# A change to a kernel

A Trainium2 kernel in raw Bass. Each change is traced through the code before it is run; then its result is given, and at the end why.

## The inputs

From the reference program:

~~~python
D_MODEL = 1024
BATCH = 1
SEQ = 256
DEPTH = 2
DEC_BATCH = 8
DEC_SEQ = 1
PAST_LEN = 2048
PAGE_SIZE = 128
N_MIXERS = 2
N_RET_LAYERS = (DEPTH + 1) // 2
N_GLA_LAYERS = DEPTH // 2
RET_HEADS = 4
RET_DK = D_MODEL // RET_HEADS
RET_DV = 2 * RET_DK
RET_CHUNK = 64
ROPE_BASE = 10000.0
GLA_HEADS = 4
GLA_DK = D_MODEL // (2 * GLA_HEADS)
GLA_DV = D_MODEL // GLA_HEADS
GLA_RANK = 16
GLA_TAU = 16.0
GLA_CHUNK = 16
N_EXPERTS = 64
TOP_K = 8
N_GROUPS = 8
TOPK_GROUPS = 4
D_EXPERT = D_MODEL // 4
D_SHARED = D_EXPERT
ROUTED_SCALE = 2.5
MOE_BLOCK = 128
EPS = 1e-6
kernel_name = "hybrid_retnet_gla_moe_adaln_step"
_drawn_inputs = setup_inputs
def setup_inputs(seed: int = 0) -> dict:
    key = jax.random.key(seed)
    ks = iter(jax.random.split(key, 40))
    def nrm(shape, scale):
        return jax.random.normal(next(ks), shape, jnp.float32) * scale
    def gain(shape):
        return 1.0 + nrm(shape, 0.02)
    D = D_MODEL
    ret_w = 2 * RET_HEADS * RET_DK + 2 * RET_HEADS * RET_DV
    gla_w = 2 * GLA_HEADS * GLA_DK + 2 * GLA_HEADS * GLA_DV
    return {
        "x_prompt": nrm((BATCH, SEQ, D), 1.0),
        "x_sample": nrm((DEC_BATCH, DEC_SEQ, D), 1.0),
        "state_ret": nrm((N_RET_LAYERS, DEC_BATCH, RET_HEADS, RET_DK, RET_DV), 0.1),
        "state_gla": nrm((N_GLA_LAYERS, DEC_BATCH, GLA_HEADS, GLA_DK, GLA_DV), 0.1),
        "c_prompt": nrm((BATCH, D), 1.0),
        "c_sample": nrm((DEC_BATCH, D), 1.0),
        "ret_w_in": nrm((N_RET_LAYERS, D, ret_w), D ** -0.5),
        "ret_norm_g": gain((N_RET_LAYERS, RET_HEADS * RET_DV)),
        "ret_w_out": nrm((N_RET_LAYERS, RET_HEADS * RET_DV, D), (RET_HEADS * RET_DV) ** -0.5),
        "gla_w_in": nrm((N_GLA_LAYERS, D, gla_w), D ** -0.5),
        "gla_w_a1": nrm((N_GLA_LAYERS, D, GLA_RANK), D ** -0.5),
        "gla_w_a2": nrm((N_GLA_LAYERS, GLA_RANK, GLA_HEADS * GLA_DK), GLA_RANK ** -0.5),
        "gla_b_a": nrm((N_GLA_LAYERS, GLA_HEADS * GLA_DK), 0.1),
        "gla_norm_g": gain((N_GLA_LAYERS, GLA_HEADS * GLA_DV)),
        "gla_w_out": nrm((N_GLA_LAYERS, GLA_HEADS * GLA_DV, D), (GLA_HEADS * GLA_DV) ** -0.5),
        "ada_w": nrm((DEPTH, D, 6 * D), 0.5 * D ** -0.5),
        "ada_b": nrm((DEPTH, 6 * D), 0.02),
        "norm_mix_g": gain((DEPTH, D)),
        "norm_ffn_g": gain((DEPTH, D)),
        "moe_w_router": nrm((DEPTH, D, N_EXPERTS), D ** -0.5),
        "moe_router_bias": nrm((DEPTH, N_EXPERTS), 0.01),
        "moe_w_gate": nrm((DEPTH, N_EXPERTS, D, D_EXPERT), D ** -0.5),
        "moe_w_up": nrm((DEPTH, N_EXPERTS, D, D_EXPERT), D ** -0.5),
        "moe_w_down": nrm((DEPTH, N_EXPERTS, D_EXPERT, D), D_EXPERT ** -0.5),
        "sh_w_gate": nrm((DEPTH, D, D_SHARED), D ** -0.5),
        "sh_w_up": nrm((DEPTH, D, D_SHARED), D ** -0.5),
        "sh_w_down": nrm((DEPTH, D_SHARED, D), D_SHARED ** -0.5),
        "final_norm_g": gain((D,)),
    }
def setup_inputs(seed=0):
    import zlib
    import numpy as np
    out = dict(_drawn_inputs(seed))
    spreads = {}
    factors = {'ret_norm_g': 2.702, 'gla_norm_g': 5.946, 'final_norm_g': 3.088}
    for name, (base, spread) in spreads.items():
        noise = np.random.default_rng([zlib.crc32(name.encode()), seed]).standard_normal(out[name].shape)
        drawn = base * np.exp(spread * noise) if base else spread * noise
        out[name] = __import__('jax').numpy.asarray(drawn.astype(out[name].dtype))
    for name, factor in factors.items():
        out[name] = (out[name] * factor).astype(out[name].dtype)
    return out
~~~

## The kernel

This version passes the check below. Parts that the changes do not touch are left out, as marked.

~~~python
import concourse.bass as bass
import numpy as np
from concourse import mybir
from contextlib import ExitStack
F32 = mybir.dt.float32
BF16 = mybir.dt.bfloat16
I32 = mybir.dt.int32
ALU = mybir.AluOpType
ACT = mybir.ActivationFunctionType
AX = mybir.AxisListType
P = 128
D = 1024
# ... lines 13 to 21 left out
GH, GDK, GDV = 4, 128, 256
# ... lines 23 to 25 left out
DE = D // 4
FC = DE // P
# ... lines 28 to 30 left out
XPAIRS = (XB + 1) // 2
# ... lines 32 to 80 left out
class Chain:
    def __init__(self, sem):
        self.sem, self.n = sem, 0
    def link(self, eng, ins):
        self.n += 1
        ins.then_inc(self.sem, 1)
        eng.wait_ge(self.sem, self.n)
class Core:
    pass
def build(nc, inp, out):
    ctx = ExitStack()
    with ctx:
# ... lines 93 to 102 left out
        k.gathered = [[nc.alloc_semaphore(name=f"moe{layer}_{n}") for n in ("rows_gathered", "extra_rows_gathered")]
# ... lines 104 to 106 left out
        k.sem = lambda name: k.mine.append(nc.alloc_semaphore(name=name)) or k.mine[-1]
# ... lines 108 to 137 left out
        for n, (what, _) in enumerate(k.plan):
# ... lines 139 to 190 left out
FIRST = 2
# ... lines 192 to 212 left out
def setup(k):
    nc, inp = k.nc, k.inp
    s_tab, s_in, s_cond = k.sem("tables_loaded"), k.sem("inputs_loaded"), k.sem("cond_loaded")
    s_silu, s_tr, s_cp = k.sem("cond_silu"), k.sem("inputs_transposed"), k.sem("transposed_copied")
# ... lines 217 to 221 left out
    with nc.Block() as block:
        @block.sync
        def _(sp):
# ... lines 225 to 231 left out
            for name, rows in (("ada_b", 96), ("norm_mix_g", 16), ("norm_ffn_g", 16), ("ret_norm_g", 16),
# ... lines 233 to 236 left out
                sp.dma_start(vn[at % P:at % P + rows, at // P, :], src).then_inc(s_in, 16)
                at += rows
# ... lines 239 to 244 left out
        def _(pe):
# ... lines 246 to 252 left out
            for t, rows in ((0, 128), (1, 36)):
                mm = nc.tensor.transpose(k.ps[:, 1, t * P:t * P + rows], vn[0:rows, t, :], k.ident[0:rows, 0:rows])
# ... lines 255 to 268 left out
            nc.vector.tensor_copy(k.before16[:, :], k.const("before"))
# ... lines 270 to 286 left out
def cond_transpose(k, out, rows):
    for m in range(2):
        mm = k.nc.tensor.transpose(out[:, m * P:(m + 1) * P], rows[:, m * P:(m + 1) * P], k.ident)
    return mm
def cond_store(k, layer, group, src):
    mod = k.mod[:, layer].rearrange("p g c s -> p (g c) s")
    bias = k.ada_b[:, layer].rearrange("p g c -> p (g c)")
    to = bass.ds(group * 8, 8)
    src = src[:, 0:256].rearrange("p (m j s) -> p j m s", m=2, j=4)[:, :, :, 0:NCOND]
    return k.nc.vector.tensor_tensor(mod[:, to, :].rearrange("p (j m) s -> p j m s", m=2), src,
                                     bias[:, to].rearrange("p (j m) -> p j m", m=2).unsqueeze(3)
# ... lines 298 to 301 left out
def conditioning(k):
    nc = k.nc
    s_row, s_tr, s_out = (k.sem(f"mod_{n}") for n in ("rows_out", "transposed", "out"))
    rows = k.scratch[:, 6000:6000 + FIRST * 256].rearrange("p (g n) -> p g n", g=FIRST)
    groups = [k.places["ada"][4 * g:4 * g + 4] for g in range(FIRST)]
    with nc.Block() as block:
# ... lines 308 to 311 left out
        def _(pe):
# ... lines 313 to 316 left out
            for g in range(FIRST):
                pe.wait_ge(s_row, g + 1)
                cond_transpose(k, k.ps[:, 4 + g], rows[:, g]).then_inc(s_tr, 1)
        @block.scalar
        def _(act):
            for g in range(FIRST):
                for n in groups[g]:
                    wait_used(k, act, n)
                nc.scalar.copy(rows[:, g], k.ps[:, g, 0:256]).then_inc(s_row, 1)
# ... lines 326 to 332 left out
class Norm:
    def __init__(self, k, layer, which, sq, tmp, root):
# ... lines 335 to 337 left out
        self.s_sq, self.s_sum, self.s_ms, self.s_rt, self.s_prod, self.s_h, self.s_samples = (
            k.sem(f"norm{tag}_{n}") for n in ("squared", "summed", "meansq", "root", "scaled", "chunk", "samples"))
# ... lines 340 to 381 left out
def norm(k, layer, which, fetch=None, old=()):
# ... lines 383 to 388 left out
    s_new = k.sem(f"norm{layer}{which}_experts_added")
# ... lines 390 to 433 left out
def retention(k):
# ... lines 435 to 437 left out
    def area(cols):
        at[0] += cols
        assert at[0] <= k.size
        return sc[:, at[0] - cols:at[0]]
# ... lines 442 to 463 left out
    s_rot, s_vc = k.sem("ret_rotated"), k.sem("ret_values_copied")
    s_row, s_crt, s_mod = k.sem("mod_later_rows_out"), k.sem("mod_later_transposed"), k.sem("mod_later_out")
    loads = k.places["ret_in"]
    groups = [k.places["ada"][4 * g:4 * g + 4] for g in range(FIRST, DEPTH * 6)]
    with nc.Block() as block:
# ... lines 469 to 499 left out
        def _(v):
            for t in range(16):
# ... lines 502 to 511 left out
                for j, (a, b) in enumerate(((x1, cos), (x2, sin), (x1, sin), (x2, cos))):
                    ins = nc.vector.scalar_tensor_tensor(tmp[:, j], a, scale, b, ALU.mult, ALU.mult)
                ins.then_inc(s_rot, 1)
# ... lines 515 to 521 left out
        def _(act):
            for t in range(16):
                if t >= 8:
                    wait_used(k, act, loads[t])
                    for m in range(2):
                        ins = nc.scalar.copy(vo[:, 2 * (t - 8) + m], k.ps[:, 2 * (t % 2) + m, 0:T])
                    ins.then_inc(s_vc, 1)
                if t in AFTER:
# ... lines 530 to 534 left out
                    nc.scalar.copy(cond_rows[:, g % 2], k.ps[:, 4 + g % 2, 0:256]).then_inc(s_row, 1)
    tr, trs, s_at, s_o, s_st = (k.sem(f"ret_{n}") for n in ("tokens_first", "keys_first", "scores", "heads", "state"))
    c_v, c_k, c_at, c_o, c_st = (k.sem(f"ret_{n}") for n in (
        "values_out", "keys_out", "scores_out", "heads_out", "state_out"))
    s_v3 = k.sem("ret_sample_values_split")
    c_out = k.stored["ret_state_stored"]
    with nc.Block() as block:
# ... lines 542 to 592 left out
        def _(act):
            for h in range(RH):
# ... lines 595 to 597 left out
                for j in range(2):
                    nc.scalar.copy(vn[:, h % 2, j, :], k.ps[:, j, :])
                nc.scalar.copy(vs[0:COPIES, h * RDV:(h + 1) * RDV], k.ps[0:COPIES, 3, :]).then_inc(c_v, 1)
                act.wait_ge(s_o, h + 1)
                for c in range(2):
                    ins = nc.scalar.copy(vo[:, 4 * h + 2 * c:4 * h + 2 * c + 2, 0:TP],
                                         k.ps[:, 5 + c, :].rearrange("p (c t) -> p c t", c=2))
                ins.then_inc(c_o, 1)
        @block.vector
        def _(v):
# ... lines 608 to 610 left out
            for h in range(RH):
# ... lines 612 to 614 left out
                for j in range(2):
                    ins = nc.vector.tensor_scalar(kn[:, h % 2, j, :], k.ps[:, 2, j * TP:(j + 1) * TP],
                                                  k.const("kdec")[:, j * RH + h:j * RH + h + 1], None, ALU.mult)
                ins.then_inc(c_k, 1)
# ... lines 619 to 640 left out
    s_bc, s_out, s_new, s_q, s_sil, s_cm, s_or, s_ot = (k.sem(f"ret_sample_{n}") for n in (
        "values_spread", "outer", "state_new", "read", "gate_silu", "compacted", "rows_out", "rows_transposed"))
    s_ldb = [k.sem(f"ret_sample_state_loaded{b}") for b in range(8)]
# ... lines 644 to 738 left out
def project_heads(k, tag, o, per, heads, gain, gate, center, n_out, width, layer):
# ... lines 740 to 743 left out
    s_mu, s_cen, s_sq, s_ss, s_ms, s_rt, s_rs, s_sc, s_on, s_add = (k.sem(f"{tag}_norm_{n}") for n in (
        "sums", "centered", "squared", "square_sums", "meansq", "root", "reciprocal", "scaled", "gated",
        "residual_added"))
    s_half = k.sem(f"{tag}_first_half_projected")
# ... lines 748 to 754 left out
    bank = lambda n: 4 + n if n < 4 else n - 4
    with nc.Block() as block:
# ... lines 757 to 763 left out
        def _(pe):
# ... lines 765 to 772 left out
            def product(n, c):
                w = slot(k, n_out + n // per_slot, width)
                m = n % per_slot
                mm = nc.tensor.matmul(k.ps[:, bank(n), 0:T], w[:, c, m * P:(m + 1) * P], o[:, c, :], start=(c == 0),
# ... lines 777 to 818 left out
        def _(v):
# ... lines 820 to 847 left out
            for n in range(outs):
# ... lines 849 to 852 left out
                add_gated(k, v, n, k.ps[:, bank(n), :], k.mod[:, layer, 2], small).then_inc(s_add, 1)
# ... lines 854 to 856 left out
def gla(k):
# ... lines 858 to 860 left out
    def area(cols):
        at[0] += cols
        assert at[0] <= k.size
        return sc[:, at[0] - cols:at[0]]
# ... lines 865 to 893 left out
    s_w, s_low, s_lowc, s_z, s_zc, s_qk, s_abs, s_exp, s_ln, s_cum, s_edge = (k.sem(f"gla_{n}") for n in (
# ... lines 895 to 900 left out
    with nc.Block() as block:
# ... lines 902 to 929 left out
        def _(act):
            act.wait_ge(s_low, 1)
            nc.scalar.copy(low, k.ps[0:RANK, 4, 0:T]).then_inc(s_lowc, 1)
# ... lines 933 to 936 left out
            for t in range(8):
                wait_used(k, act, n_in + t)
                for m in range(2):
                    n = 2 * t + m
                    src = k.ps[:, 2 * (t % 2) + m, 0:T]
                    if t < 2:
                        ins = nc.scalar.activation(q[:, n], src, ACT.Copy, scale=GDK ** -0.5)
                    elif t < 4:
                        ins = nc.scalar.copy(kk[:, n - 4], src)
                    else:
                        ins = nc.scalar.copy(vo[:, n - 8], src)
                    ins.then_inc(s_qk, 1)
# ... lines 949 to 959 left out
        def _(v):
            link = lambda ins: k.dve.link(v, ins)
# ... lines 962 to 976 left out
    tv, s_f, s_e, s_kt, s_a, s_s1, s_o, s_s2 = (k.sem(f"gla_{n}") for n in (
        "tokens_first", "factors", "decayed", "keys_first", "scores", "state_mid", "heads", "state_last"))
    c_v, c_k, c_a, c_s1, c_o, c_s2 = (k.sem(f"gla_{n}") for n in (
        "values_out", "keys_out", "scores_out", "state_mid_out", "heads_out", "state_out"))
    s_v3 = k.sem("gla_sample_values_split")
    c_out = k.stored["gla_state_stored"]
    with nc.Block() as block:
# ... lines 984 to 1025 left out
        def _(act):
# ... lines 1027 to 1040 left out
            for h in range(GH):
# ... lines 1042 to 1046 left out
                nc.scalar.copy(vn.rearrange("p j n -> p (j n)"), k.ps[:, 0, :])
                nc.scalar.copy(vs[0:COPIES, h * GDV:(h + 1) * GDV], k.ps[0:COPIES, 1, 0:GDV]).then_inc(c_v, 1)
                act.wait_ge(s_o, h + 1)
                nc.scalar.copy(vo[:, 2 * h:2 * h + 2, 0:TP], k.ps[:, 6, :].rearrange("p (c t) -> p c t", c=2))\
# ... lines 1051 to 1090 left out
    s_bc, s_out, s_new, s_q, s_sil, s_cm, s_or, s_ot = (k.sem(f"gla_sample_{n}") for n in (
        "values_spread", "outer", "state_new", "read", "gate_silu", "compacted", "rows_out", "rows_transposed"))
    s_ldb = [k.sem(f"gla_sample_state_loaded{b}") for b in range(2)]
# ... lines 1094 to 1182 left out
def final(k):
    nc, out = k.nc, k.out
    norm(k, DEPTH, 0)
    s_tr, s_cp, s_st = k.sem("y_token_major"), k.sem("y_copied"), k.sem("y_stored")
# ... lines 1187 to 1208 left out
def experts(k, layer):
# ... lines 1210 to 1212 left out
    def area(cols):
        at[0] += cols
        assert at[0] <= k.size, at[0]
        return sc[:, at[0] - cols:at[0]]
    tag = f"moe{layer}"
    PAIRS = EPI // 2
# ... lines 1219 to 1222 left out
    eye_w = area(PAIRS * TT * EW // 2).bitcast(BF16).rearrange("p (b t n) -> p b t n", b=PAIRS, t=TT)
    slot_token = area(PAIRS * T // 2).bitcast(BF16).rearrange("p (b t) -> p b t", b=PAIRS)
    sh_silu = sc[:, at[0]:at[0] + FC * T].rearrange("p (m t) -> p m t", m=FC)
    sh_hid = sc[:, at[0] + FC * T:at[0] + 2 * FC * T].rearrange("p (m t) -> p m t", m=FC)
    silu = area(PAIRS * DE).rearrange("p (b f) -> p b f", b=PAIRS)
    hid = area(PAIRS * DE).rearrange("p (b f) -> p b f", b=PAIRS)
    hid_t = area(PAIRS * DE).rearrange("p (b m s) -> p b m s", b=PAIRS, m=FC)
    row_area = area(PAIRS * 3 * D // 2)
    row_parts = row_area.bitcast(BF16).rearrange("p (b s d) -> p b s d", b=PAIRS, s=3)
    token_rows = row_area.rearrange("p (t d) -> p t d", t=TT)
    rest = area(2 * 512).rearrange("p (b n) -> p b n", b=2)
    acc = area(DC * T).rearrange("p (c t) -> p c t", c=DC)
    w_parts = area(TT * NE * 3 // 2).bitcast(BF16).rearrange("p (t e s) -> p t e s", t=TT, e=NE)
    own = area(PAIRS * TT * 6).rearrange("p (b t n) -> p b t n", b=PAIRS, t=TT)
    slot_weight = area(PAIRS)
    rows_at = area(PAIRS).bitcast(I32)
    wr = area(DC * NE).rearrange("p (c e) -> p c e", c=DC)
    bias = area(NE)
    score_t = area(T)[0:NE, :]
    def grid():
        return area(TT * NE).rearrange("p (t e) -> p t e", t=TT)
    score, biased, left, open_left, weight, w_rest, key = (grid() for _ in range(7))
    chosen = area(TT * NE // 2).bitcast(BF16).rearrange("p (t e) -> p t e", t=TT)
    picked, picked_key = (area(EPI * TT * NE).rearrange("p (b t e) -> p b t e", b=EPI, t=TT) for _ in range(2))
    w_picked = area(TT * NE * 3).rearrange("p (t e s) -> p t e s", t=TT, e=NE)
    best = area(TT * NG * 8).rearrange("p (t g n) -> p t g n", t=TT, g=NG)
    beats = area(TT * NG * NG).rearrange("p (t g n) -> p t g n", t=TT, g=NG)
    ties = w_rest.rearrange("p t (g n) -> p t g n", g=NG)
    gscore = area(TT * NG).rearrange("p (t g) -> p t g", t=TT)
    gmask = area(TT * NG).rearrange("p (t g) -> p t g", t=TT)
    top = area(TT * 8).rearrange("p (t n) -> p t n", t=TT)
# ... lines 1254 to 1257 left out
    extra = area(1 + XB).bitcast(I32)
# ... lines 1259 to 1272 left out
    s_w, s_log, s_sig, s_sc, s_rk, s_ch, s_nat, s_natc, s_kept = (k.sem(f"{tag}_{n}") for n in (
        "router_loaded", "logits", "scores", "scores_token_major", "ranks", "chosen", "token_major",
        "token_major_out", "rows_stored"))
    s_shs, s_shg, s_shh, s_shd, s_shx, s_eye, s_rkc, s_w0 = (k.sem(f"{tag}_{n}") for n in (
# ... lines 1277 to 1279 left out
    s_got, x_row = k.gathered[layer]
    (s_hot, s_idx, s_idxc, s_gat, g_even, g_odd, s_ht, s_htc, s_own, s_sil, s_hid, s_hidt, s_hidtc, s_dn,
     s_rhi, s_rest, s_mid, s_part, s_scat, s_add, s_count) = (k.sem(f"{tag}_{n}") for n in (
         "one_hot", "rows_listed", "rows_listed_out", "gathered", "gathered_out_even",
         "gathered_out_odd", "slots_first", "slots_first_out", "slot_weight", "silu", "hidden",
         "hidden_transposed", "hidden_transposed_out", "down", "row_high", "row_rest", "row_middle", "row_parts",
         "spread", "added", "extra_counted"))
    x_gu_load, x_dn_load = k.sem(f"{tag}_extra_gate_up_loaded"), k.sem(f"{tag}_extra_down_loaded")
    X_LOADS = [(0, 0), (1, 0), (0, 1), (1, 1), (2, 0), (2, 1)]
    KEPT = len(X_LOADS)
    x_slots = {load: (n_end + KEPT + i) % RING for i, load in enumerate(X_LOADS)}
    number = extra[0:1, 0:1]
    def place(kind, e):
        return n_moe + PLACE[(kind, e)]
    (x_hot, x_idx, x_idxc, x_gat, x_ht, x_got, x_tok, x_gu, x_sil, x_hid, x_hidt, x_hidtc, x_dn, x_hi,
     x_rest, x_part, x_scat, x_add, x_step, x_own, x_go) = (k.sem(f"{tag}_extra_{n}") for n in (
         "one_hot", "rows_listed", "rows_listed_out", "gathered", "slots_first", "gathered_out",
         "slots_first_out", "gate_up", "silu", "hidden", "hidden_transposed", "hidden_transposed_out", "down",
         "row_high", "row_rest", "row_parts", "spread", "added", "vector_step", "slot_weight", "listing_seen"))
    XSTEPS = 11
    def own_weights(p):
        return nc.vector.scalar_tensor_tensor(
            own[:, p], k.ps[:, 4 + p, 0:TT * EW].rearrange("p (t n) -> p t n", t=TT)[:, :, P:EW], 1.0,
            k.const("own").unsqueeze(1).to_broadcast([P, TT, 6]), ALU.mult, ALU.mult,
            accum_out=slot_weight[:, p:p + 1])
    def row_numbers(pairs, bank=4):
        return nc.vector.tensor_scalar(rows_at[:, 0:pairs],
                                       k.ps[:, bank:bank + pairs, IDX:IDX + 1].rearrange("p b n -> p (b n)"),
                                       -1.0, float(ABSENT), ALU.mult, ALU.add)
    def fetch_rows(pool, p, sem):
        pool.indirect_dma_start(xtok[:, p, :], None, h_rows[:, :],
                                bass.IndirectOffsetOnAxis(ap=rows_at[:, p:p + 1], axis=0),
                                bounds_check=ABSENT - 1, oob_is_err=False).then_inc(sem, 16)
    def place_tokens(v, i):
        steps = [0]
        def link(ins):
            steps[0] += 1
            ins.then_inc(x_step, 1)
            v.wait_ge(x_step, XSTEPS * i + steps[0])
        some, some_key = picked[:, 0:2], picked_key[:, 0:2]
        keys = key.unsqueeze(1).to_broadcast([P, 2, TT, NE])
        bound = lambda a: a.unsqueeze(2).unsqueeze(3).to_broadcast([P, 2, TT, NE])
        nc.vector.tensor_tensor(some, keys, bound(low), ALU.is_ge)
        link(nc.vector.tensor_tensor(some_key, keys, bound(high), ALU.is_lt))
        link(nc.vector.tensor_tensor(some, some, some_key, ALU.mult))
        link(nc.vector.tensor_tensor(some_key, some, keys, ALU.mult))
        link(nc.vector.tensor_reduce(found[:, 0:2], some_key, AX.X, ALU.add))
        link(nc.vector.tensor_tensor(found[:, 0:2], found[:, 0:2], low.unsqueeze(2).to_broadcast([P, 2, TT]),
# ... lines 1328 to 1340 left out
    def expert_weight(name, e):
        w = inp[name][layer].rearrange("e " + rows_of(name).format("e p"), p=P)
        return w[bass.ds(e, 1)].rearrange("o p k n -> (o p) k n")
# ... lines 1344 to 1348 left out
    def block_expert(sp, at):
        return sp.value_load(extra[0:1, at:at + 1] if isinstance(at, int) else extra[0:1, bass.ds(at, 1)],
# ... lines 1351 to 1354 left out
    with nc.Block() as block:
# ... lines 1356 to 1377 left out
            with sp.If(sp.value_load(number, min_val=0, max_val=XPAIRS - 2) > 0):
                load_extra(sp, X_LOADS, pair_experts(sp, 0))
        @block.gpsimd
        def _(pool):
            nc.gpsimd.memset(xtok, 0.0).then_inc(s_eye, 1)
            for p in range(PAIRS):
                for t in range(2):
                    nc.gpsimd.tensor_copy(eye_w[:, p, t, 0:P], ident16).then_inc(s_eye, 1)
                nc.gpsimd.tensor_copy(eye_w[:, p, 2, P - NS:P], ident16[:, 0:NS]).then_inc(s_eye, 1)
            pool.wait_ge(s_eye, 1 + 3 * PAIRS)
            pool.wait_ge(s_kept, 16 * TT)
            for r in range(LAST + 1):
                pool.wait_ge(s_idxc, r + 1)
                if r:
                    pool.wait_ge(s_gat, 4 * r)
                for p in range(PAIRS):
                    fetch_rows(pool, p, s_got)
        def list_rows(pe, r, bank=4):
            pe.wait_ge(s_hot, r + 1)
            for p in range(PAIRS):
                for t in range(TT):
                    mm = nc.tensor.matmul(k.ps[:, bank + p, IDX:IDX + 1],
                                          hot[:, t, 2 * p:2 * p + 2, :].rearrange("p e s -> p (e s)"),
                                          k.row16[:, t:t + 1], start=(t == 0), stop=(t == TT - 1))
            mm.then_inc(s_idx, 1)
        def gather(pe, r):
            pe.wait_ge(s_got, 16 * PAIRS * (r + 1))
            for q in range(2 * PAIRS):
                p, b = divmod(q, 2)
                if q >= 2:
                    pe.wait_ge(g_odd if b else g_even, 2 * r + 1)
                for c in range(4):
                    d0 = (4 * b + c) * P
                    mm = nc.tensor.transpose(k.ps[:, b, c * P:(c + 1) * P], xtok[:, p, d0:d0 + P], ident)
                mm.then_inc(s_gat, 1)
# ... lines 1413 to 1419 left out
        def slots_first(pe):
            for p in range(PAIRS):
                mm = spread_slots(pe, p)
            mm.then_inc(s_ht, 1)
# ... lines 1424 to 1434 left out
        def pe_round(pe, r, first, last, lists):
            pe.wait_ge(g_even, 2 * r + 2)
            pe.wait_ge(g_odd, 2 * r + 2)
            for p in range(PAIRS):
                for e in (2 * p, 2 * p + 1):
                    for name in ("moe_w_gate", "moe_w_up"):
                        n = place(name, e)
                        pe.wait_ge(k.ring_full[n % RING], 16 * (r + n // RING + 1))
                for j, name in enumerate(("moe_w_gate", "moe_w_up")):
                    for c in range(DC):
                        for e in (2 * p, 2 * p + 1):
                            n, lo = place(name, e), CAP * (e % 2)
                            mm = nc.tensor.matmul(k.ps[lo:lo + CAP, 2 + p, j * DE:(j + 1) * DE],
                                                  xg[:, p, c, lo:lo + CAP], slot(k, n, DE)[:, c, :],
# ... lines 1449 to 1456 stand in the diff
            for p in range(PAIRS):
                pe.wait_ge(s_hid, PAIRS * r + p + 1)
                for m in range(FC):
                    mm = nc.tensor.transpose(k.ps[:, 6 + p, m * P:(m + 1) * P],
                                             hid[:, p, m * P:(m + 1) * P], ident)
                mm.then_inc(s_hidt, 1)
            if not last:
                if not first:
                    pe.wait_ge(s_add, DC * r + DC)
                gather(pe, r + 1)
                pe.wait_ge(s_htc, r + 1)
                slots_first(pe)
            for p in range(PAIRS):
# ... lines 1470 to 1473 left out
                for half in range(2):
                    if p:
                        pe.wait_ge(s_rest, 4 * r + 2 * (p - 1) + half + 1)
                    for m in range(FC):
                        for e in (2 * p, 2 * p + 1):
                            n, lo = place("moe_w_down", e), CAP * (e % 2)
                            mm = nc.tensor.matmul(k.ps[lo:lo + CAP, 6 + half, :], hid_t[:, p, m, lo:lo + CAP],
                                                  slot(k, n, D)[:, m, half * 512:(half + 1) * 512],
                                                  start=(m == 0), stop=(m == FC - 1))
                            if half == 1 and m == FC - 1:
                                mm.then_inc(k.ring_free[n % RING], 1)
                            elif half == 0 and m == FC - 1 and e % 2:
                                mm.then_inc(s_dn, 1)
            if lists:
                list_rows(pe, r + 2)
        @block.tensor
        def _(pe):
# ... lines 1491 to 1518 left out
            shared(0, 0, range(DC)).then_inc(s_shg, 1)
            token_major(2, *TOKENS[2])
            shared(0, 1, range(DC)).then_inc(k.ring_free[n_sh % RING], 1)
            pe.wait_ge(s_ch, 1)
            for u in range(TT + 1):
                for s in range(min(u + 1, TT)):
                    mm = nc.tensor.matmul(k.ps[:, 1, u * NE:(u + 1) * NE],
                                          k.ones16[:, :] if s != u else k.before16[:, :], chosen[:, s, :],
                                          start=(s == 0), stop=(s == min(u, TT - 1)))
            mm.then_inc(s_rk, 1)
            wait_slot(k, pe, n_sh + 1)
            shared(1, 0, range(DC))
# ... lines 1531 to 1551 stand in the diff
                pe_round(pe, r, False, False, True)
            pe_round(pe, ROUNDS - 1, False, False, False)
            pe_round(pe, LAST, False, True, False)
            spread(pe, LAST)
        def one_hot(v, r):
            nc.vector.tensor_tensor(hot, left[:, :, bass.ds(r * EPI, EPI)].unsqueeze(3).to_broadcast([P, TT, EPI, CAP]),
                                    slot_number.unsqueeze(1).unsqueeze(1).to_broadcast([P, TT, EPI, CAP]),
                                    ALU.is_equal).then_inc(s_hot, 1)
        def round_weights(src):
            return nc.vector.tensor_copy(eye_w[:, :, :, P:EW], src.rearrange("p t (b e) s -> p b t (e s)", b=PAIRS))
        def take(eng, r, b, copy, sem):
            for p in range(PAIRS):
                eng.wait_ge(s_gat, 4 * r + 2 * p + b + 1)
                copy(xg[:, p, 4 * b:4 * b + 4, :].rearrange("p c n -> p (c n)"), k.ps[:, b, :]).then_inc(sem, 1)
        def rows_done(eng, r, p, half):
            if half == 0:
                eng.wait_ge(s_dn, PAIRS * r + p + 1)
# ... lines 1569 to 1575 stand in the diff
                link(nc.vector.scalar_tensor_tensor(blocks, count, CAP * j + 0.5, blocks, ALU.is_gt, ALU.add))
            link(nc.vector.tensor_tensor_scan(ends, ones[:, 0:NE], blocks, 0.0, ALU.mult, ALU.add))
            link(nc.vector.tensor_tensor(shift, ends, blocks, ALU.subtract))
# ... lines 1579 to 1584 stand in the diff
            link(nc.vector.tensor_reduce(found[0:1, 0, 0:1], lookup[0:1, 1:XPAIRS], AX.X, ALU.add))
            link(nc.vector.tensor_copy(extra[0:1, 0:1], found[0:1, 0, 0:1]))
            crossed = compare[0:1, 0:8 * NE].rearrange("p (b e) -> p b e", b=8)
            for b in range(0, XB, 8):
                link(nc.vector.tensor_tensor(crossed, ends[0:1, :].unsqueeze(1).to_broadcast([1, 8, NE]),
                                             iota[0:1, b:b + 8].unsqueeze(2).to_broadcast([1, 8, NE]), ALU.is_le))
                link(nc.vector.tensor_reduce(lookup[0:1, b:b + 8], crossed, AX.X, ALU.add))
            link(nc.vector.tensor_scalar(lookup[0:1, 0:XB], lookup[0:1, 0:XB], NE - 1.0, None, ALU.min))
            link(nc.vector.tensor_copy(extra[0:1, 1:1 + XB], lookup[0:1, 0:XB]))
            nc.vector.memset(limits[:, 0:1], 1.0 + EPI * CAP)
            nc.vector.memset(limits[:, 1:3], 1.0 + (EPI + 1) * CAP)
            nc.vector.memset(limits[:, 3:4], 1.0 + (EPI + 2) * CAP).then_inc(s_count, 1)
        def place_first(v):
            link = lambda ins: k.dve.link(v, ins)
            nc.vector.tensor_scalar(block_low, iota[:, 0:EPI], float(CAP), 1.0, ALU.mult, ALU.add)
            nc.vector.tensor_scalar(block_high, iota[:, 1:1 + EPI], float(CAP), 1.0, ALU.mult, ALU.add)
            link(nc.vector.tensor_scalar(block_base, iota[:, 0:EPI], float(CAP), None, ALU.mult))
            keys = key.unsqueeze(1).to_broadcast([P, EPI, TT, NE])
            bound = lambda a: a.unsqueeze(2).unsqueeze(3).to_broadcast([P, EPI, TT, NE])
            nc.vector.tensor_tensor(picked, keys, bound(block_low), ALU.is_ge)
            link(nc.vector.tensor_tensor(picked_key, keys, bound(block_high), ALU.is_lt))
            link(nc.vector.tensor_tensor(picked, picked, picked_key, ALU.mult))
            link(nc.vector.tensor_tensor(picked_key, picked, keys, ALU.mult))
            link(nc.vector.tensor_reduce(found, picked_key, AX.X, ALU.add))
            nc.vector.tensor_tensor(x_found, found, block_base.unsqueeze(2).to_broadcast([P, EPI, TT]), ALU.subtract)
            for j in range(EPI):
                link(nc.vector.tensor_tensor(w_picked, w_parts,
                                             picked[:, j].unsqueeze(3).to_broadcast([P, TT, NE, 3]), ALU.mult))
                link(nc.vector.tensor_reduce(w_sum[:, j], w_picked.rearrange("p t e s -> p t s e"), AX.X, ALU.add))
            link(nc.vector.tensor_copy(x_w.rearrange("p t b s -> p b t s"), w_sum))
        @block.vector
        def _(v):
            link = lambda ins: k.dve.link(v, ins)
# ... lines 1618 to 1627 left out
            for t in range(TT):
                for g in range(NG):
                    ins = nc.vector.max(out=best[:, t, g, :], in_=biased[:, t, g * 8:(g + 1) * 8])
            link(ins)
# ... lines 1632 to 1646 left out
            for t in range(TT):
                ins = nc.vector.max(out=top[:, t, :], in_=biased[:, t, :])
            link(ins)
            for t in range(TT):
                ins = nc.vector.match_replace(out=open_left[:, t, :], in_to_replace=top[:, t, :],
                                              in_values=biased[:, t, :], imm_value=-3.0e38)
            link(ins)
            nc.vector.tensor_tensor(chosen[0:NS, 2, :], open_left[0:NS, 2, :], biased[0:NS, 2, :], ALU.not_equal)
            nc.vector.tensor_tensor(chosen[:, 0:2], open_left[:, 0:2], biased[:, 0:2], ALU.not_equal).then_inc(s_ch, 1)
            v.wait_ge(s_ch, 1)
            v.wait_ge(s_rk, 1)
            ranks = k.ps[:, 1, 0:TT * NE].rearrange("p (t e) -> p t e", t=TT)
            link(nc.vector.scalar_tensor_tensor(left, ranks, 1.0, chosen, ALU.add, ALU.mult))
            one_hot(v, 0)
            link(nc.vector.tensor_copy(count, k.ps[:, 1, TT * NE:(TT + 1) * NE]))
            nc.vector.tensor_copy(score[0:NS, 2, :], scores[0:NS, 2, :])
            nc.vector.tensor_copy(score[:, 0:2], scores[:, 0:2]).then_inc(s_rkc, 1)
            v.wait_ge(s_rkc, 1)
            link(nc.vector.tensor_tensor(weight, score, chosen, ALU.mult))
            link(nc.vector.tensor_reduce(total, weight, AX.X, ALU.add))
            v.wait_ge(s_idx, 1)
            row_numbers(PAIRS, bank=6).then_inc(s_idxc, 1)
            link(nc.vector.tensor_scalar(w_sum[:, 0, :, 0], k.const("valid"), -1.0, 1.0, ALU.mult, ALU.add))
            link(nc.vector.tensor_tensor(total, total, w_sum[:, 0, :, 0], ALU.add))
            link(nc.vector.reciprocal(total, total))
            link(nc.vector.tensor_tensor(weight, weight, total.unsqueeze(2).to_broadcast([P, TT, NE]), ALU.mult))
            link(nc.vector.tensor_scalar(weight, weight, SCALE, None, ALU.mult))
            link(nc.vector.tensor_copy(w_parts[:, :, :, 0], weight))
            link(nc.vector.tensor_tensor(w_rest, weight, w_parts[:, :, :, 0], ALU.subtract))
            link(nc.vector.tensor_copy(w_parts[:, :, :, 1], w_rest))
            link(nc.vector.tensor_tensor(w_parts[:, :, :, 2], w_rest, w_parts[:, :, :, 1], ALU.subtract))
            round_weights(w_parts[:, :, 0:EPI, :]).then_inc(s_w0, 1)
            wait_used(k, v, n_sh + 1)
            for m in range(FC):
                v.wait_ge(s_shs, m + 1)
                nc.vector.tensor_tensor(sh_hid[:, m], sh_silu[:, m], k.ps[:, 4 + m, 0:T], ALU.mult).then_inc(s_shh, 1)
            def add_spread(r):
                v.wait_ge(s_add, DC * (r + 1))
                for c in range(DC):
                    v.wait_ge(s_scat, DC * r + c + 1)
                    nc.vector.tensor_tensor(acc[:, c, :], acc[:, c, :], k.ps[:, c % 2, 0:T], ALU.add).then_inc(s_add, 1)
            def next_slots(r):
                v.wait_ge(s_ht, r)
# ... lines 1690 to 1696 stand in the diff
                for p in range(PAIRS):
                    own_weights(p).then_inc(s_own, 1)
                v.wait_ge(s_own, PAIRS * r + PAIRS)
                for p in range(PAIRS):
                    v.wait_ge(s_sil, PAIRS * r + p + 1)
                    nc.vector.scalar_tensor_tensor(hid[:, p, :], silu[:, p, :], slot_weight[:, p:p + 1],
                                                   k.ps[:, 2 + p, DE:2 * DE], ALU.mult, ALU.mult).then_inc(s_hid, 1)
                if not first:
                    add_spread(r - 1)
                if not last:
                    take(v, r + 1, 0, nc.vector.tensor_copy, g_even)
                if slots:
                    slots(r + 2)
                for q in range(2 * PAIRS):
# ... lines 1711 to 1713 left out
                    if not first or q >= 2:
                        v.wait_ge(s_part, 4 * r + q - 1)
                    nc.vector.tensor_tensor(rest[:, half], k.ps[:, 6 + half, :], row_parts[:, p, 0, cols],
                                            ALU.subtract).then_inc(s_rest, 1)
                    v.wait_ge(s_rest, 4 * r + q + 1)
                    nc.vector.tensor_copy(row_parts[:, p, 1, cols], rest[:, half]).then_inc(s_mid, 1)
                    v.wait_ge(s_mid, 4 * r + q + 1)
                    nc.vector.tensor_tensor(row_parts[:, p, 2, cols], rest[:, half], row_parts[:, p, 1, cols],
                                            ALU.subtract).then_inc(s_part, 1)
            def extra_slots(r):
                v.wait_ge(s_ht, r)
                round_weights(x_w)
                nc.vector.tensor_tensor(hot.rearrange("p t b s -> p b t s"),
                                        x_found.unsqueeze(3).to_broadcast([P, EPI, TT, CAP]),
# ... lines 1728 to 1738 stand in the diff
            round_(ROUNDS - 1, False, False, True, None)
            round_(LAST, False, True, False, None)
            add_spread(LAST)
        @block.scalar
        def _(act):
            def token_rows_out(t, n):
                act.wait_ge(s_nat, t + 1)
                nc.scalar.copy(token_rows[0:n, t, :].rearrange("p (k q) -> p k q", k=DC),
                               k.ps[0:n, 6:8, :].rearrange("p b (q k) -> p k (b q)", k=DC)).then_inc(s_natc, 1)
                act.wait_ge(s_natc, t + 1)
                if t < 2:
                    act.dma_start(h_rows[2 * NS + t * P:2 * NS + (t + 1) * P, :], token_rows[:, t, :])\
# ... lines 1751 to 1759 left out
            for m in range(FC):
# ... lines 1761 to 1767 left out
            def slots_out(r):
                act.wait_ge(s_own, PAIRS * r + PAIRS)
                nc.scalar.copy(slot_token[:, :, 0:TP].rearrange("p b (t n) -> p b t n", t=2),
                               k.ps[:, 4:6, 0:2 * EW].rearrange("p b (t n) -> p b t n", t=2)[:, :, :, 0:P])
                nc.scalar.copy(slot_token[:, :, TP:T],
                               k.ps[:, 4:6, TT * EW - 6 - NS:TT * EW - 6]).then_inc(s_htc, 1)
            def round_(r, first, last):
# ... lines 1775 to 1778 left out
                if first:
                    act.wait_ge(s_ht, 1)
                else:
                    act.wait_ge(s_scat, DC * r)
                slots_out(r)
                for p in range(PAIRS):
                    act.wait_ge(s_hidt, PAIRS * r + p + 1)
                    nc.scalar.copy(hid_t[:, p].rearrange("p m s -> p (m s)"), k.ps[:, 6 + p, 0:DE])\
                        .then_inc(s_hidtc, 1)
                if not last:
                    take(act, r + 1, 1, nc.scalar.copy, g_odd)
                for q in range(2 * PAIRS):
                    p, half = divmod(q, 2)
                    rows_done(act, r, p, half)
                    nc.scalar.copy(row_parts[:, p, 0, half * 512:(half + 1) * 512], k.ps[:, 6 + half, :])\
                        .then_inc(s_rhi, 1)
            take(act, 0, 1, nc.scalar.copy, g_odd)
            for c in range(DC):
                if c < DC - 1:
                    act.wait_ge(s_shd, c + 1)
                else:
                    wait_used(k, act, n_sh + 2)
                nc.scalar.copy(acc[:, c, :], k.ps[:, DOWN_BANK[c % 4], 0:T]).then_inc(s_shx, 1)
            round_(0, True, False)
            with act.Fori(1, ROUNDS) as r:
                round_(r, False, False)
            round_(LAST, False, True)
    with nc.Block() as block:
        @block.sync
        def _(sp):
            pairs = sp.value_load(number, min_val=0, max_val=XPAIRS - 2)
            with sp.If(pairs > 1):
                with sp.Fori(1, pairs) as i:
                    which_ = pair_experts(sp, i)
                    sp.wait_ge(x_gu, i)
                    load_extra(sp, X_LOADS[0:4], which_)
                    sp.wait_ge(x_dn, 2 * i)
                    load_extra(sp, X_LOADS[4:6], which_)
        @block.gpsimd
        def _(pool):
            pairs = pool.value_load(number, min_val=0, max_val=XPAIRS - 2)
            with pool.If(pairs > 0):
                with pool.Fori(0, pairs) as i:
                    pool.wait_ge(x_idxc, i + 1)
                    pool.sem_inc(x_go, 1)
                    fetch_rows(pool, 0, x_row)
        @block.tensor
        def _(pe):
# ... lines 1827 to 1839 left out
            pairs = pe.value_load(number, min_val=0, max_val=XPAIRS - 2)
            with pe.If(pairs > 0):
                select(0)
                with pe.Fori(0, pairs) as i:
# ... lines 1844 to 1862 left out
                    for m in range(FC):
# ... lines 1864 to 1867 left out
                    for half in range(2):
                        for m in range(FC):
                            for j in range(2):
                                lo = CAP * j
                                mm = nc.tensor.matmul(k.ps[lo:lo + CAP, 6 + half, :], hid_t[:, 0, m, lo:lo + CAP],
                                                      slot(k, x_slots[2, j], D)[:, m, half * 512:(half + 1) * 512],
                                                      start=(m == 0), stop=(m == FC - 1))
# ... lines 1875 to 1886 left out
        def _(v):
            v.sem_inc(x_add, DC)
            pairs = v.value_load(number, min_val=0, max_val=XPAIRS - 2)
            with v.If(pairs > 0):
                place_tokens(v, 0)
                with v.Fori(0, pairs) as i:
                    v.wait_ge(x_idx, i + 1)
                    row_numbers(1, bank=5).then_inc(x_idxc, 1)
# ... lines 1895 to 1918 left out
        def _(act):
            pairs = act.value_load(number, min_val=0, max_val=XPAIRS - 2)
            with act.If(pairs > 0):
                with act.Fori(0, pairs) as i:
                    for b in range(2):
                        act.wait_ge(x_gat, 2 * i + b + 1)
                        nc.scalar.copy(xg[:, 0, 4 * b:4 * b + 4, :].rearrange("p c n -> p (c n)"), k.ps[:, b, :])\
# ... lines 1926 to 1928 left out
                    nc.scalar.copy(slot_token[:, 0, 0:TP].rearrange("p (t n) -> p t n", t=2),
                                   k.ps[:, 4, 0:2 * EW].rearrange("p (t n) -> p t n", t=2)[:, :, 0:P])
                    nc.scalar.copy(slot_token[:, 0, TP:T], k.ps[:, 4, TT * EW - 6 - NS:TT * EW - 6])\
# ... lines 1932 to 1935 left out
                    nc.scalar.copy(hid_t[:, 0].rearrange("p m s -> p (m s)"), k.ps[:, 3, 0:DE]).then_inc(x_hidtc, 1)
                    for half in range(2):
                        act.wait_ge(x_dn, 2 * i + half + 1)
                        nc.scalar.copy(row_parts[:, 0, 0, half * 512:(half + 1) * 512], k.ps[:, 6 + half, :])\
# ... lines 1940 to 1963 left out
~~~

## The check

Each version is built for the chip and then run in the instruction-level simulator with its race detector on. The run must end, and the outputs must be finite and agree with the reference within bounds. A version can fail by a data race, a semaphore race, a deadlock, NaN or inf, wrong values, a read of memory that it has not written, or a refusal by the build. The simulator fills memory that was never written with NaN and refuses most reads of bytes that still belong to an earlier tile. The race detector takes semaphore waits and drains, with what follows from them, as order. Queue order serves between TensorE's matmuls and transposes, except in the row-tile case below; on another engine it does not order a compute instruction's write after an earlier compute instruction's read, whatever the distance. It also counts as data races, when nothing orders them, two engines on one PSUM bank and 32-partition quadrant, reads included; two matmuls from different row tiles of one tiling mode into one bank and quadrant; and two Pool instructions in which different Q7 cores both read or both write the same 16 partitions, the cores being counted from each operand's start partition. A wait on an engine's compute instruction covers its earlier compute instructions. Most reads of SBUF or PSUM bytes last written under another tensor's name are refused, padding included.

## Change 1, to the kernel above

~~~diff
--- before.py
+++ after.py
@@ -1449,8 +1449,6 @@
                                                   start=(c == 0), stop=(c == DC - 1))
                             if c == DC - 1:
                                 mm.then_inc(k.ring_free[n % RING], 1)
-                if first and p == 0:
-                    list_rows(pe, 1)
             if not first:
                 spread(pe, r - 1)
                 pe.wait_ge(s_part, 4 * r)
@@ -1531,21 +1529,24 @@
             pe.wait_ge(s_natc, TT)
             list_rows(pe, 0, bank=6)
             shared(1, 1, range(DC)).then_inc(k.ring_free[(n_sh + 1) % RING], 1)
-            pe.wait_ge(s_rkc, 1)
-            gather(pe, 0)
+            pe.wait_ge(s_eye, 1 + 3 * PAIRS)
+            pe.wait_ge(s_w0, 1)
+            pe.wait_ge(s_shh, FC)
+            slots_first(pe)
             wait_slot(k, pe, n_sh + 2)
-            pe.wait_ge(s_shh, FC)
             w = slot(k, n_sh + 2, D)
+            pe.wait_ge(s_idxc, 1)
             for c in range(DC):
+                if c == 4:
+                    list_rows(pe, 1, bank=0)
                 if c >= 4:
                     pe.wait_ge(s_shx, c - 3)
                 for m in range(FC):
                     mm = nc.tensor.matmul(k.ps[:, DOWN_BANK[c % 4], 0:T], w[:, m, c * P:(c + 1) * P], sh_hid[:, m],
                                           start=(m == 0), stop=(m == FC - 1))
                 mm.then_inc(s_shd if c < DC - 1 else k.ring_free[(n_sh + 2) % RING], 1)
-            pe.wait_ge(s_eye, 1 + 3 * PAIRS)
-            pe.wait_ge(s_w0, 1)
-            slots_first(pe)
+            pe.wait_ge(s_idxc, 2)
+            gather(pe, 0)
             pe.wait_ge(s_shx, DC)
             pe_round(pe, 0, True, False, True)
             with pe.Fori(1, ROUNDS - 1) as r:
@@ -1569,7 +1570,7 @@
             else:
                 n = place("moe_w_down", 2 * p + 1)
                 eng.wait_ge(k.ring_free[n % RING], r + n // RING + 1)
-        def count_extra(v):
+        def count_blocks(v):
             link = lambda ins: k.dve.link(v, ins)
             link(nc.vector.tensor_scalar(blocks, count, CAP + 0.5, None, ALU.is_gt))
             for j in range(2, (T - 1) // CAP + 1):
@@ -1579,6 +1580,8 @@
             link(nc.vector.tensor_scalar(shift, shift, float(CAP), -float(CAP), ALU.mult, ALU.add))
             link(nc.vector.tensor_tensor(key, left, shift.unsqueeze(1).to_broadcast([P, TT, NE]), ALU.add))
             link(nc.vector.scalar_tensor_tensor(key, left, CAP + 0.5, key, ALU.is_gt, ALU.mult))
+        def find_experts(v):
+            link = lambda ins: k.dve.link(v, ins)
             link(nc.vector.tensor_scalar(lookup[0:1, 0:1], ends[0:1, NE - 1:NE], -float(EPI), None, ALU.add))
             link(nc.vector.tensor_scalar(lookup[0:1, 1:XPAIRS], iota[0:1, 0:XPAIRS - 1], 2.0, lookup[0:1, 0:1],
                                          ALU.mult, ALU.is_lt))
@@ -1690,7 +1693,7 @@
                 round_weights(w_parts[:, :, bass.ds(r * EPI, EPI), :])
                 one_hot(v, r)
             def round_(r, first, last, lists, slots):
-                if lists:
+                if lists and not first:
                     v.wait_ge(s_idx, r + 2)
                     row_numbers(PAIRS).then_inc(s_idxc, 1)
                 v.wait_ge(s_ht, r + 1)
@@ -1728,11 +1731,15 @@
                                         slot_number.unsqueeze(1).unsqueeze(1).to_broadcast([P, EPI, TT, CAP]),
                                         ALU.is_equal).then_inc(s_hot, 1)
             v.sem_inc(s_add, DC)
+            next_slots(1)
+            v.wait_ge(s_idx, 2)
+            v.wait_ge(s_got, 16 * PAIRS)
+            row_numbers(PAIRS, bank=0).then_inc(s_idxc, 1)
+            count_blocks(v)
             take(v, 0, 0, nc.vector.tensor_copy, g_even)
-            next_slots(1)
-            count_extra(v)
+            find_experts(v)
+            place_first(v)
             round_(0, True, False, True, next_slots)
-            place_first(v)
             with v.Fori(1, ROUNDS - 2) as r:
                 round_(r, False, False, True, next_slots)
             round_(ROUNDS - 2, False, False, True, extra_slots)
~~~

### Trace

1. Hunks in order.
 - `pe_round`: `list_rows(pe, 1)` (banks 4 and 5, column IDX) is removed from round 0.
 - Tensor block: `slots_first` moves before the shared down product, behind `s_eye`, `s_w0` and `s_shh`. A wait `s_idxc` >= 1 is added. `list_rows(pe, 1, bank=0)` is placed at c == 4. `gather(pe, 0)` moves after the down product, behind `s_idxc` >= 2. The wait on `s_rkc` goes.
 - Vector: `count_extra` is split into `count_blocks` and `find_experts`.
 - `round_`: the row numbers are skipped when `first`.
 - Vector main: `next_slots(1)`, waits on `s_idx` 2 and `s_got` 16*PAIRS, `row_numbers(bank=0)`, `count_blocks`, `take`, `find_experts` and `place_first` all come before round 0.
 - The scalar block is not in the diff.

2. Removed wait `s_rkc` >= 1. It kept PE off banks 0 and 1 while Vector read `ranks`, `count` and `scores`. The new first writer of banks 0 and 1 is `list_rows(pe, 1, bank=0)`. PE has by then passed `pe.wait_ge(s_w0, 1)`. Vector signals `s_w0` in `round_weights(w_parts[:, :, 0:EPI, :]).then_inc(s_w0, 1)`, behind its own `v.wait_ge(s_rkc, 1)`. The bank reads are therefore still ordered before the write.

3. Early `slots_first`. `own_weights` reads `k.ps[:, 4 + p, ...]`, so the result lies in banks 4 and 5. The up product was read there by `nc.vector.tensor_tensor(sh_hid[:, m], sh_silu[:, m], k.ps[:, 4 + m, 0:T], ...)`, which signals `s_shh`. PE waits for FC = 2 of those. Its operands are `hot` and `eye_w`: the pool part of `eye_w` is covered by `s_eye` and the weight part by `s_w0`. `hot` for round 0 was already awaited in `list_rows(pe, 0, bank=6)`. The body of `spread_slots` is left out, but these waits cover the printed users.

4. `list_rows(pe, 0, bank=6)` writes banks 6 and 7, which Vector reads in `row_numbers(PAIRS, bank=6)`. Do the down products overwrite them early? The tuple `DOWN_BANK` is left out. The new `pe.wait_ge(s_idxc, 1)` stands before the loop, so that read is finished whichever banks it names.

5. Vector's new order.
 - `next_slots(1)` waits `s_ht` >= 1. PE gives that in `slots_first`, which needs only `s_eye`, `s_w0` and `s_shh`, all signalled earlier on Vector or by Pool. Then `one_hot(v, 1)` takes `s_hot` to 2.
 - `hot` is overwritten after `s_ht` 1, and that wait covers PE's earlier reads of it, `list_rows(0)` included.
 - `v.wait_ge(s_idx, 2)` needs `list_rows(pe, 1, bank=0)`, issued by PE at c == 4 before `s_shx` is waited. PE's `pe.wait_ge(s_hot, 2)` is met, so `s_idx` reaches 2.
 - `v.wait_ge(s_got, 16 * PAIRS)` means 32 with PAIRS = 2 (XPAIRS and EPI are left out, but four `range(2 * PAIRS)` steps match `4 * r`). Pool fetches after `s_idxc` 1, so it is met. `rows_at` is then overwritten only after the DMAs that read it have landed.
 - `row_numbers` takes `s_idxc` to 2. Pool's r = 1 turn passes `s_idxc` 2 and stops at `s_gat` >= 4, so `xtok` is safe.

6. Do PE and Scalar still meet in the down loop? PE runs c = 0, 1, 2, 3 with no `s_shx` wait, and each signals `s_shd`, reaching 4. At c = 4 it issues `list_rows`, then `pe.wait_ge(s_shx, c - 3)`, that is `s_shx` >= 1.

7. Who raises `s_shx`? Scalar, in `nc.scalar.copy(acc[:, c, :], k.ps[:, DOWN_BANK[c % 4], 0:T]).then_inc(s_shx, 1)`. In the scalar block the statement before that loop is `take(act, 0, 1, nc.scalar.copy, g_odd)`. With r = 0, p = 0, b = 1, `take` does `eng.wait_ge(s_gat, 4 * r + 2 * p + b + 1)`, which is `s_gat` >= 2. Scalar's instruction stream is in order, as the Trainium skill's architecture overview gives each engine its own stream and program counter, so the `acc` copies are not reached until this wait is met.

8. Who raises `s_gat`? Only `gather`, through `mm.then_inc(s_gat, 1)`, once per q. The first two increments come from q = 0 and 1 of `gather(pe, 0)`. In the new text that call stands after the whole down loop, behind `pe.wait_ge(s_idxc, 2)`.
 Before the change, `gather(pe, 0)` preceded the loop, so Scalar was fed first. Now:
 - PE at c = 4 holds for `s_shx` >= 1 with `s_gat` = 0.
 - Scalar holds for `s_gat` >= 2 with `s_shx` = 0.
 Neither can move.

9. Can anything else break that cycle? The extra block uses its own `x_gat`. No printed line raises `s_shx` elsewhere, and the diff leaves the scalar order alone. A left-out line between the shared silu and `def slots_out` would have to add a copy with `s_shx`, but the loop of 8 copies already totals the DC that `pe.wait_ge(s_shx, DC)` asks for. Vector meanwhile passes `count_blocks` and halts in `take(v, 0, 0, ...)` at `s_gat` >= 1. Pool halts at `s_gat` >= 4. All four stand still in layer 0.

10. Could a race be seen before that point? New accesses reached before the halt are the writes of banks 0 and 1 (step 2), their read by `row_numbers` after `s_idx` 2, and the `rows_at` rewrite (step 5). `count_blocks` runs on Vector with `link` after each instruction. It reads `count` and `left`, both linked, and writes `key`; `blocks`, `ends` and `shift` have left-out areas. `list_rows` and the down products come from one engine and do not contend. Nothing there is unordered.

11. `place_first` and `find_experts` before round 0 are not reached. `place_first` reads `key` and `w_parts`, both made earlier, so they add no earlier fault.

12. The certain fault is the cycle of steps 6 to 8, independent of schedule and met in the first layer's expert block. The forecast is a hang: PE waits for `s_shx` 1 while Scalar waits for `s_gat` 2.

Verdict before the run: it deadlocks (chance of passing: 3 in 100).

### Result

The version deadlocked.

~~~text
DeadlockException: Deadlock detected!
simulate(): machine quiescent with 61 timeline(s) still parked — deadlock:
  core 0 I-3076: parked on SemWait { wait: SyncWait { sync_type: semaphore, id: 122, ant_name: Some("ring_free10"), wait_mode: sem_ge_imm, wait_value: Some(7), wait_reg: None }, receive_overhead_ns: 0 }
  core 0 I-3296: parked on SemWait { wait: SyncWait { sync_type: semaphore, id: 228, ant_name: Some("moe0_gathered"), wait_mode: sem_ge_imm, wait_value: Some(4), wait_reg: None }, receive_overhead_ns: 8 }
  core 0 I-3566: parked on SemWait { wait: SyncWait { sync_type: semaphore, id: 214, ant_name: Some("moe0_shared_out"), wait_mode: sem_ge_imm, wait_value: Some(1), wait_reg: None }, receive_overhead_ns: 29 }
  core 0 I-4555: parked on SemWait { wait: SyncWait { sync_type: semaphore, id: 228, ant_name: Some("moe0_gathered"), wait_mode: sem_ge_imm, wait_value: Some(1), wait_reg: None }, receive_overhead_ns: 7 }
[cut]
~~~

## Trying a fix

Steps 6 to 9 found this. `moe0_shared_out` 1 is likely PE's `s_shx`; `moe0_gathered` 1 is Vector's and 4 is Pool's `s_gat`. `ring_free10` 7 is likely a loader behind them; Scalar's wait is cut. Scalar must copy `acc` before its first `take`.

~~~diff
--- before.py
+++ after.py
@@ -1800,5 +1800,4 @@
                     nc.scalar.copy(row_parts[:, p, 0, half * 512:(half + 1) * 512], k.ps[:, 6 + half, :])\
                         .then_inc(s_rhi, 1)
-            take(act, 0, 1, nc.scalar.copy, g_odd)
             for c in range(DC):
                 if c < DC - 1:
@@ -1807,4 +1806,5 @@
                     wait_used(k, act, n_sh + 2)
                 nc.scalar.copy(acc[:, c, :], k.ps[:, DOWN_BANK[c % 4], 0:T]).then_inc(s_shx, 1)
+            take(act, 0, 1, nc.scalar.copy, g_odd)
             round_(0, True, False)
             with act.Fori(1, ROUNDS) as r:
~~~

Scalar now answers each `s_shd` with `s_shx`, so PE finishes the down loop and gathers, with both `take` calls running alongside the gather. Every semaphore total stays the same. The old order makes it likely that `DOWN_BANK` avoids banks 0, 1, 4 and 5, so the early row list and slots do not collide with the products. The remaining risk is `place_first` before round 0, since some of its areas are left out and could share bytes with round 0. Chance of passing: 86 in 100.

The patched version passed the check.

The run confirms that the moved `take` cures the fault: `s_shx` no longer waits behind `s_gat`, and `place_first` before round 0 did no harm there. The patched version was not run on a chip. The forecast guessed the left-out `DOWN_BANK`; a pass fits that guess but does not show its values. The whole change is kept, and Scalar's first `take` now follows all DC `acc` copies. Only the first four had to come before it, since PE's last wait inside the loop is for `s_shx` >= 4. No other printed place needs mending.

## Why change 1 failed

The rule comes from the code's own semaphores: a wait must not stand ahead of the increment that it indirectly needs. In the first kernel the same Scalar order was safe because `gather(pe, 0)` preceded the down loop, so the `take` was fed before PE asked for any `s_shx`. A chip would hang too (not run); the Trainium skill's page on debugging hangs lists unsatisfiable semaphore waits as a cause.

The trace in hindsight. The forecast of the trace was right, and steps 6 to 8 decided it. The recounts hold: `s_shd` reaches 4, Pool waits for 4, Vector for 1, and the first `s_shx` wait is for 1.

The aside in step 5 that XPAIRS is left out is wrong: `XPAIRS = (XB + 1) // 2` is printed, and only the value of `XB` is missing; PAIRS comes from `EPI`. Two statements lean on the left-out `DOWN_BANK`: step 2, "The new first writer of banks 0 and 1 is `list_rows(pe, 1, bank=0)`", and step 10, "Nothing there is unordered". The first kernel supports both. There the down products for c = 0 to 3, which use all four entries of the tuple, follow `gather(pe, 0)` with no printed wait for the last `take` of bank 0 or bank 1, so an entry of 0 or 1 would have raced, and that kernel passed. Step 10's list of new accesses is incomplete: the early `slots_first` also writes banks 4 and 5, and `next_slots(1)` rewrites the weight part of `eye_w` and `hot`. Step 3 orders the first behind `s_shh`, and `v.wait_ge(s_ht, r)` orders the second, so no race follows. Step 9 leaned on left-out Scalar lines, and both results bear it out.

To carry over. When a producer call is moved past a wait on its engine, or past a loop that holds one, list every consumer wait on the producer's semaphore and check whether that consumer's engine still owes the passed wait an increment, directly or through another engine, that is issued after the consumer's wait.
